# A change to a kernel

A Trainium2 kernel in raw Bass. Each change is traced through the code before it is run; then its result is given, and at the end why.

## The inputs

From the reference program:

~~~python
D_MODEL = 1024
BATCH = 1
SEQ = 1024
DEPTH = 1
DEC_BATCH = 1
DEC_SEQ = 32
PAST_LEN = 512
CHUNK = 64
D_PLE = 256
D_MIX = D_MODEL
D_A = D_MIX // 4
H_A = 4
GMLP_CHUNK = 128
D_B = D_MIX // 4
CONV_W = 3
D_C = D_MIX // 2
H_C = 4
DV_C = D_C // H_C
DK_C = DV_C // 2
GATE_RANK = 16
GATE_TAU = 16.0
D_FF = 2816
EPS = 1e-6
SPLIT_SIZES = (D_A, D_A, D_B, D_B, D_B, H_C * DK_C, H_C * DK_C, D_C, D_C, GATE_RANK)
P_TOT = sum(SPLIT_SIZES)
SPLIT_IDX = tuple(int(s) for s in np.cumsum(SPLIT_SIZES)[:-1])
kernel_name = "hybrid_streaming_gmlp_conv_gla_step"
_drawn_inputs = setup_inputs
def setup_inputs(seed: int = 0) -> dict:
    key = jax.random.key(seed)
    ks = jax.random.split(key, 32)
    def nrm(k, shape, scale=1.0):
        return jax.random.normal(k, shape, jnp.float32) * scale
    def gain(k, shape):
        return 1.0 + 0.05 * jax.random.normal(k, shape, jnp.float32)
    return {
        "x_prompt": nrm(ks[0], (BATCH, SEQ, D_MODEL)),
        "x_sample": nrm(ks[1], (DEC_BATCH, DEC_SEQ, D_MODEL)),
        "p_prompt": nrm(ks[2], (DEPTH, BATCH, SEQ, D_PLE)),
        "p_sample": nrm(ks[3], (DEPTH, DEC_BATCH, DEC_SEQ, D_PLE)),
        "state_conv": nrm(ks[4], (DEPTH, DEC_BATCH, CONV_W - 1, D_B)),
        "state_gla": nrm(ks[5], (DEPTH, DEC_BATCH, H_C, DK_C, DV_C), 0.5),
        "norm_ffn1": gain(ks[6], (DEPTH, D_MODEL)),
        "w_ffn1_gate": nrm(ks[7], (DEPTH, D_MODEL, D_FF), D_MODEL ** -0.5),
        "w_ffn1_up": nrm(ks[8], (DEPTH, D_MODEL, D_FF), D_MODEL ** -0.5),
        "w_ffn1_down": nrm(ks[9], (DEPTH, D_FF, D_MODEL), D_FF ** -0.5),
        "norm_mix": gain(ks[10], (DEPTH, D_MODEL)),
        "w_in": nrm(ks[11], (DEPTH, D_MODEL, P_TOT), D_MODEL ** -0.5),
        "w_s": nrm(ks[12], (DEPTH, H_A, GMLP_CHUNK, GMLP_CHUNK), GMLP_CHUNK ** -0.5),
        "b_s": 1.0 + 0.01 * jax.random.normal(ks[13], (DEPTH, H_A, GMLP_CHUNK), jnp.float32),
        "conv_w": nrm(ks[14], (DEPTH, CONV_W, D_B), CONV_W ** -0.5),
        "w_gate2": nrm(ks[15], (DEPTH, GATE_RANK, H_C * DK_C), GATE_RANK ** -0.5),
        "b_gate2": nrm(ks[16], (DEPTH, H_C * DK_C), 0.1),
        "gla_norm": gain(ks[17], (DEPTH, D_C)),
        "w_o": nrm(ks[18], (DEPTH, D_MIX, D_MODEL), D_MIX ** -0.5),
        "norm_ffn2": gain(ks[19], (DEPTH, D_MODEL)),
        "w_ffn2_gate": nrm(ks[20], (DEPTH, D_MODEL, D_FF), D_MODEL ** -0.5),
        "w_ffn2_up": nrm(ks[21], (DEPTH, D_MODEL, D_FF), D_MODEL ** -0.5),
        "w_ffn2_down": nrm(ks[22], (DEPTH, D_FF, D_MODEL), D_FF ** -0.5),
        "norm_ple": gain(ks[23], (DEPTH, D_MODEL)),
        "w_ple_gate": nrm(ks[24], (DEPTH, D_MODEL, D_MODEL), D_MODEL ** -0.5),
        "w_ple_proj": nrm(ks[25], (DEPTH, D_PLE, D_MODEL), D_PLE ** -0.5),
        "final_norm": gain(ks[26], (D_MODEL,)),
    }
def setup_inputs(seed=0):
    import zlib
    import numpy as np
    out = dict(_drawn_inputs(seed))
    spreads = {}
    factors = {'b_s': 8.0, 'gla_norm': 3.966, 'norm_ffn2': 3.879, 'norm_ple': 8.0}
    for name, (base, spread) in spreads.items():
        noise = np.random.default_rng([zlib.crc32(name.encode()), seed]).standard_normal(out[name].shape)
        drawn = base * np.exp(spread * noise) if base else spread * noise
        out[name] = __import__('jax').numpy.asarray(drawn.astype(out[name].dtype))
    for name, factor in factors.items():
        out[name] = (out[name] * factor).astype(out[name].dtype)
    return out
~~~

## The kernel

This version passes the check below. Parts that the changes do not touch are left out, as marked.

~~~python
from contextlib import ExitStack
import concourse.bass as bass
from concourse import mybir
P = 128
F32 = mybir.dt.float32
F32R = mybir.dt.float32r
ALU = mybir.AluOpType
ACT = mybir.ActivationFunctionType
def hybrid_trunk(nc, a, o):
    (y_prompt, y_sample, conv_prompt, gla_prompt, conv_sample, gla_sample, v_sample) = o
    depth, batch, seq, d_ple = a["p_prompt"].shape
    _, dec_batch, dec, d = a["x_sample"].shape[0:1] + a["x_sample"].shape[0:1] + a["x_sample"].shape[1:]
    assert depth == 1 and batch == 1 and dec_batch == 1
    ff = a["w_ffn1_gate"].shape[2]
    T = seq + dec
    KT = d // P
    FT = ff // P
    NB = 3
    TB = T // NB
    assert TB * NB == T and TB <= 512 and FT % 2 == 0
    NTILE = seq // P
    heads, dk, dv = a["state_gla"].shape[2:]
    L = 64
    NPAIR = heads // 2
# ... lines 25 to 30 left out
    COL_U, COL_VA, COL_B, COL_C, COL_X, COL_Q, COL_K, COL_V, COL_R = 0, 2, 4, 6, 8, 10, 12, 14, 18
# ... lines 32 to 36 left out
    HT, TQ = T // 2, T // 4
# ... lines 38 to 66 left out
    u_big = [take_unit(g) for g in g_big]
    g_r = g_big[NTILE:] + [take((SET_B, SET_A)[i % 2]) for i in range(3)]
    u_r = u_big[NTILE:] + [take_unit(g) for g in g_r[1:]]
    g_wo = [take((SET_A, SET_B)[j % 2]) for j in range(KT)]
# ... lines 71 to 77 stand in the diff
    def xg_before(norm):
        return {1: 0, 3: KT}[norm]
    NROUND = 3
    N_STATE_OUT = 9
    N_MIX_IN = GL_ROWS // rank + heads + 2
# ... lines 83 to 108 left out
    for n, (idx, only) in enumerate(order):
# ... lines 110 to 126 left out
    with ctx:
        base = (nc.sbuf_base + 63) // 64 * 64
        top = [base]
        def at(name, shape, dt=F32, offset=None):
            n = 4
            for s in shape[1:]:
                n *= s
            if offset is None:
                offset = top[0]
                top[0] += (n + 31) // 32 * 32
            return nc.alloc_sbuf_tensor_at(name, shape, dt, offset=offset)
# ... lines 138 to 144 stand in the diff
        ricol = at("ricol", [P, NTILE + 1])
        r = at("r", [P, T])
        x_at = top[0]
        x = at("x", [P, KT, T])
        late = x
        SLOT = 2 * KP * HT * 4
        OPS = top[0]
        STAGE = OPS + NPROD * SLOT
        RING = STAGE + 4 * KT * P * 4
        SPARE = RING + NPROD * 2 * KP * P * 4
        assert SPARE + 2 * KT * P * 4 + 1152 <= nc.sbuf_usable_end, (SPARE, nc.sbuf_usable_end)
# ... lines 156 to 161 left out
        WOP = 2 * KP * P * 4
# ... lines 163 to 169 left out
        wh = [at(f"wh{b}", [P, KT, P], F32R, STAGE + (2 + b) * KT * P * 4) for b in range(2)]
        wl = [at(f"wl{b}", [P, KT, P], F32R, SPARE + 1152 + b * KT * P * 4) for b in range(2)]
# ... lines 172 to 192 left out
        bias = at("bias", [P, NPAIR, P])
# ... lines 194 to 207 left out
        sq2 = at("sq2", [P, T], F32, RING + 6 * WOP)
        sq3 = [at(f"sq3{b}", [P, T], F32, OPS + (2 + b) * SLOT + HOLE) for b in range(2)]
        assert RING + 6 * WOP + T * 4 <= SPARE + P
        xh3 = at("xh3", [P, KT, T], F32R, OPS + 4 * SLOT)
        xl3 = [at("xl3a", [P, KP, T], F32R, OPS + 6 * SLOT), at("xl3b", [P, KP, T], F32R, OPS)]
        sg = at("sg", [P, T], F32, OPS + SLOT)
        top[0] = OPS + SLOT + HOLE + T * 4
        hp_hi = at("hp_hi", [P, 2, T], F32R)
        h32 = at("h32", [P, T])
        top[0] += T * 4
        hp_lo = at("hp_lo", [P, 2, T], F32R)
        wpl = at("wpl", [P, 2, d], F32R)
        tg = at("tg", [P, T])
        assert h32.manual_sbuf_range[1] <= OPS + 2 * SLOT + HOLE and top[0] <= OPS + 4 * SLOT
# ... lines 222 to 230 stand in the diff
        ws_in = st_q
        flat = mix[:].rearrange("p a b -> p (a b)")
        ZW = T + 4
        zp = flat[:, 0:2 * ZW].rearrange("p (c t) -> p c t", c=2)
        cacc = flat[:, 2 * ZW:3 * ZW - 2]
        or_tile = [at(f"or_tile{b}", [P, T], F32, RING + b * T * 4)[:, 0:seq] for b in range(2)]
        r_gate = at("r_gate", [P, T], offset=RING + 2 * T * 4)
        or_samples = at("or_samples", [P, heads, dec], F32, RING + 3 * T * 4)
        assert or_samples.manual_sbuf_range[1] <= a_t.manual_sbuf_range[1] and 3 * ZW <= 4 * T
        ps = ctx.enter_context(nc.psum_tensor("ps", [P, 8, 512], F32))
# ... lines 241 to 244 left out
        def sem(name):
            return ctx.enter_context(nc.semaphore(name))
# ... lines 247 to 357 left out
        p_lo = sem("p_lo")
        wp_hi = sem("wp_hi")
        wp_lo = sem("wp_lo")
# ... lines 361 to 378 stand in the diff
        def banks(s):
            return ps[:, SETS[s]:SETS[s] + NB, 0:TB]
        def bank_of(u, idx):
# ... lines 382 to 391 left out
        def x_block(k, t, m=None):
            cs = slice((t - 1) * HT, t * HT)
            if m is None:
# ... lines 395 to 441 left out
        def xh_of(norm, j):
            return (xh if norm == 1 else xh3)[:, j, :]
        def xl_of(norm, j):
            return xl[:, j, :] if norm == 1 else xl3[j // KP][:, j % KP, :]
        def sq_of(norm, j):
            return {1: sq1[j % 2], 2: sq2, 3: sq3[j % 2]}[norm]
        def y_out(t):
            return wpst[:, t % 2, :] if t % 4 < 2 else wst[t % 2][:].rearrange("p a b -> p (a b)")
# ... lines 450 to 452 left out
        X_BANKS = (2, 4, 0, 2, 4, 6, 2, 6, 2)
# ... lines 454 to 460 left out
        def rows_of(t):
            return slice(t * P, min(t * P + P, T))
        def rank_parts(b, m):
            return wh[b][:, :, 0:GL_ROWS].rearrange("p k (c m r) -> p k c m r", c=3, m=2)[:, :, :, m, :]
        def rank_columns(b):
            return wst[b][:, :, 0:rank].unsqueeze(2).broadcast_to([P, KT, 3, rank])
        def wait_copied(eng, n):
            by_act = sum(t < n for t in BY_ACT)
            if n > by_act:
                eng.wait_ge(xt_dve, n - by_act)
# ... lines 471 to 493 stand in the diff
            s, count = used_up(n)
            eng.wait_ge(full[s], count)
        def wait_w_pair(eng, u, n=2, i=0):
            if u == 0:
                eng.wait_ge(w0_landed[n - 1], 16)
            else:
                eng.wait_ge(wp_landed[u % 2], 16 * ((u + 1) // 2) + 16 * i)
        @block.sync
        def _(sp):
            def load(n, src, dst=None):
# ... lines 504 to 510 left out
                sp.dma_start(staged(n)[:] if dst is None else dst, src).then_inc(w_landed[b], 16)
            def column_tile(w, cs):
                return w[0, :, cs].rearrange("(k p) n -> p k n", p=P)
            def load_up(u, w, cs, i=0):
                if not (isinstance(i, int) and u + 2 * i < 2):
                    sp.wait_ge(wop_lo, nth(NPROD, u - 1, 0, i))
                sp.dma_start(wpair[u % 2][:], column_tile(w, cs)).then_inc(wp_landed[u % 2], 16)
# ... lines 518 to 536 left out
            def ffn(f, wg, wu, wd):
# ... lines 538 to 540 left out
                with sp.Fori(0, PAIRS - 1) as i:
                    cs = bass.ds(i * 2 * P + 2 * P, 2 * P)
# ... lines 543 to 557 left out
                        load_h(f, w // NQ, 0, 3)
                    load_down(u + UP_UNITS + w, wd)
                    if change:
                        load_h(f, w // NQ, 3, NPROD)
# ... lines 562 to 568 stand in the diff
            def load_x(t):
                src = a["x_prompt"][0, t * P:t * P + P, :] if t < NTILE else a["x_sample"][0]
                sp.dma_start(x_tokens(t), src).then_inc(x_in[t], 16)
            def load_first(n):
                cs = slice((n - 1) * P, n * P)
                sp.dma_start(wpair[0][:, :, cs], column_tile(ffn_w1[0], cs)).then_inc(w0_landed[n - 1], 16)
# ... lines 575 to 582 left out
            load_up(1, ffn_w1[1], slice(0, 2 * P))
# ... lines 584 to 590 left out
            tiles = [COL_VA, COL_VA + 1, COL_Q, COL_Q + 1, COL_K, COL_K + 1, COL_V, COL_V + 1,
                     COL_V + 2, COL_V + 3] + [COL_B + i for i in range(6)] + [COL_U, COL_U + 1] + \
                    [COL_R + i for i in range(heads)]
            for i, c in enumerate(tiles):
                load(u_va[0] + i, column_tile(a["w_in"], slice(c * P, c * P + P)))
                if i == 1:
# ... lines 597 to 603 left out
                    for h in range(heads):
                        sp.dma_start(bias[64 * (h % 2):64 * (h % 2) + 64, h // 2, :],
                                     a["b_s"][0, h:h + 1, :].broadcast_to([64, P])).then_inc(mix_in, 16)
# ... lines 607 to 625 left out
            for j in range(KT):
                if j == 4:
                    sp.wait_ge(state_out, 16 * N_STATE_OUT)
                    sp.wait_ge(or_full, heads + 1)
# ... lines 630 to 635 left out
                if j == 5:
                    load_up(UNITS, ffn_w2[0], slice(0, 2 * P))
            sp.wait_ge(full[g_wo[-1][0]], g_wo[-1][1] + 1)
            load_up(UNITS + 1, ffn_w2[1], slice(0, 2 * P))
# ... lines 640 to 643 left out
            for j in range(KT):
                load(u_ple[j], column_tile(a["w_ple_gate"], slice(j * P, j * P + P)))
                if j == 1:
                    sp.wait_ge(prod, made(2 * UNITS - 1, 2))
                    sp.dma_start(pnat[:, 0:NTILE, :], a["p_prompt"][0, 0].rearrange("(t p) c -> p t c", p=P)
                                 ).then_inc(p_in, 16)
                    sp.dma_start(pnat[0:dec, NTILE, :], a["p_sample"][0, 0]).then_inc(p_in, 16)
# ... lines 651 to 662 stand in the diff
                    sp.dma_start(y_sample[0], y_out(t)[P - dec:P]).then_inc(outs[t % 4], 16)
            for b in range(4):
                sp.wait_ge(outs[b], 16 * len(range(b, NTILE + 1, 4)))
            sp.wait_ge(state_out, 16 * N_STATE_OUT)
        @block.gpsimd
        def _(pool):
            def add_square(norm, j):
# ... lines 670 to 672 left out
                pool.tensor_tensor(sum_of[norm][:], sum_of[norm][:], sq_of(norm, j)[:], ALU.add
                                   ).then_inc(sq_added, 1)
            def w_sums(u, i=0):
                npair = pairs_of(u)
                m = slice(0, npair)
# ... lines 678 to 704 left out
            pool.memset(ones[:], 1.0).then_inc(ones_set, 1)
            pool.memset(eps[:], EPS).then_inc(ones_set, 1)
            pool.memset(ident[:], 0.0).then_inc(ones_set, 1)
# ... lines 708 to 788 left out
            for j in range(KT - 1):
                pool.wait_ge(ple_set, j + 1)
                pool.tensor_tensor(x[:, j, :], x[:, j, :], h32[:], ALU.add).then_inc(x_added, 1)
        @block.scalar
        def _(act):
            def split_hi(n, width=P):
# ... lines 795 to 801 left out
                if width == rank:
                    act.activation(rank_parts(b, 0), rank_columns(b), ACT.Copy).then_inc(w_hi, 1)
                else:
                    act.activation(wh[b][:], staged(n)[:], ACT.Copy).then_inc(w_hi, 1)
            def x_square(t):
# ... lines 807 to 810 left out
                act.activation(x_scratch[0:w], x_tokens(t), ACT.Square, accum_out=ss[0:w, t:t + 1]).then_inc(x_sq, 1)
# ... lines 812 to 815 left out
            def x_hi(norm, j):
                act.activation(xh_of(norm, j), x[:, j, :], ACT.Copy, scale=gain(norm, j)).then_inc(xg_hi, 1)
            def square(norm, j):
# ... lines 819 to 823 left out
                act.activation((sum_of[norm] if j == 0 else sq_of(norm, j))[:], x[:, j, :], ACT.Square,
                               scale=float(d) ** -0.5).then_inc(sq_set, 1)
            def first_norm_roots():
                act.wait_ge(x_sq, NTILE + 1)
                act.activation(rcol[:, 0:NTILE], ss[:, 0:NTILE], ACT.Sqrt, bias=eps[:], scale=1.0 / d)
                act.activation(rcol[0:dec, NTILE:NTILE + 1], ss[0:dec, NTILE:NTILE + 1], ACT.Sqrt,
                               bias=eps[0:dec], scale=1.0 / d).then_inc(rms_set, 1)
# ... lines 831 to 835 left out
            def norm_log(norm):
                act.wait_ge(r_full, norm + 1)
                act.activation(r[:, seq:T], r_sample_of(norm), ACT.Ln, bias=eps[:])
                act.activation(r[:, 0:seq].rearrange("p (b n) -> p b n", b=2),
                               ps[:, r_banks(norm):r_banks(norm) + 2, :], ACT.Ln, bias=eps[:]).then_inc(log_set, 1)
            def norm_scale(norm):
                act.wait_ge(log_set, norm)
                act.activation(r[:], r[:], ACT.Exp, scale=-0.5).then_inc(r_set, 1)
            def w_op_hi(u, idx, i=0):
                npair = pairs_of(u)
                if idx in (0, 1, 6):
                    n, k = {0: (1, 1), 1: (1, 2), 6: (2, 2)}[idx]
                    wait_w_pair(act, u, n, i)
                    src = w_block(u, n, k, npair)
                else:
                    act.wait_ge(s_sum, nth(4, u, {3: 1, 2: 2, 4: 3, 5: 4}[idx], i))
                    src = wr_raw[idx][:, 0:npair]
                if u % UNITS > 0:
                    act.wait_ge(prod, made(u - 1, idx, i))
                act.activation(wr_hi[idx][:, 0:npair], src, ACT.Copy).then_inc(wop_hi, 1)
            def x_part_hi(f, idx, m):
                k, t = {0: (1, 1), 1: (2, 1), 5: (2, 2), 7: (1, 2)}[idx]
                act.activation(x_op_hi(f, idx)[:, m, :], x_block(k, t, m), ACT.Copy,
                               scale=gain(2 * f, 2 * m + k - 1)).then_inc(xop_hi, 1)
            def y12(f, m, idx):
                act.activation(x_op_raw(f, idx)[:, m, :], x_block(1, 2, m), ACT.Copy,
                               scale=gain(2 * f, 2 * m)).then_inc(y12_set, 1)
            def t1_hi(f, m, n):
                act.wait_ge(t1_raw, n)
                act.activation(x_op_hi(f, 3)[:, m, :], x_op_raw(f, 3)[:, m, :], ACT.Copy,
                               scale=gain(2 * f, 2 * m)).then_inc(xop_hi, 1)
# ... lines 867 to 870 left out
            def t3_late_hi(m):
                act.wait_ge(t3_raw, t3_at(1, m, True))
                act.activation(x_op_hi(1, 4)[:, m, :], x_op_raw(1, 4)[:, m, :], ACT.Copy).then_inc(xop_hi, 1)
            def p_hi_round(g):
                w = min(4 * P, T - 4 * P * g)
                act.wait_ge(p_full, g + 1)
                act.activation(hp_hi[:, :, 4 * P * g:4 * P * g + w], p_ps(g)[:, :, 0:w], ACT.Copy).then_inc(p_hi, 1)
# ... lines 878 to 1056 left out
            act.activation(x_op_hi(0, 4)[:], x_op_raw(0, 4)[:], ACT.Copy).then_inc(xop_hi, 1)
# ... lines 1058 to 1083 left out
            act.activation(w2_parts, w2[0:GL_ROWS, :], ACT.Copy).then_inc(w2_set, 1)
            act.wait_ge(free[g_gl[0]], released[g_gl[0]][g_gl[1]])
            act.activation(gl_parts, gl, ACT.Copy).then_inc(gl_set, 1)
            split_hi(u_qkv[0])
            for c in range(NPAIR):
                s, use = g_z[c]
                act.wait_ge(full[s], use + 1)
                act.activation(mix[:, KE + c, :].rearrange("p (b n) -> p b n", b=NB), banks(s), ACT.Abs,
                               bias=cols[:, row_of["b_gate2"] + c:row_of["b_gate2"] + c + 1]
                               ).then_inc(z_abs, 1)
                act.wait_ge(z_abs, c + 1)
                act.activation(mix[:, KE + c, :], mix[:, KE + c, :], ACT.Exp, scale=-1.0).then_inc(z_exp, 1)
# ... lines 1096 to 1110 left out
            def mixers(p, e, w=P):
# ... lines 1112 to 1126 left out
                act.activation(wh[n % 2][:], wst[n % 2][:], ACT.Copy).then_inc(w_hi, 1)
# ... lines 1128 to 1130 left out
                act.activation(v_n[0:w, :], ps[0:w, 3, :], ACT.Copy).then_inc(v_n_set, 1)
                act.wait_ge(ln_mean, t + 1)
                act.activation(ln[0:w, 8:9], ln[0:w, 7:8], ACT.Sqrt, bias=eps[0:w]).then_inc(ln_root, 1)
# ... lines 1134 to 1147 left out
            def o_log(n):
                act.wait_ge(or_full, n + 1)
                if n == 0:
                    act.activation(or_samples[:].rearrange("p h n -> p (h n)"), ps[:, 6, 0:heads * dec], ACT.Ln,
                                   bias=eps[:]).then_inc(o_log_set, 1)
# ... lines 1153 to 1155 left out
                act.activation(or_tile[n % 2].rearrange("p (b n) -> p b n", b=2), ps[:, 6:8, :], ACT.Ln,
                               bias=eps[:]).then_inc(o_log_set, 1)
            def o_scale(n):
                act.wait_ge(o_log_set, n + 1)
                t_ = or_samples[:].rearrange("p h n -> p (h n)") if n == 0 else or_tile[n % 2]
                act.activation(t_, t_, ACT.Exp, scale=-0.5).then_inc(o_scaled, 1)
# ... lines 1162 to 1172 left out
            def y_part(k):
# ... lines 1174 to 1185 left out
                act.activation(xh[:, k, :], y_of(k), ACT.Copy).then_inc(y_hi, 1)
# ... lines 1187 to 1215 left out
            for j in range(KT):
                if 0 < j < KT - 1:
                    split_hi(u_wo[j + 1])
                if j == KT - 3:
                    act.wait_ge(state_out, 16 * N_STATE_OUT)
                    act.wait_ge(or_full, heads + 1)
# ... lines 1222 to 1258 left out
            first_sum(UNITS, 3, sr[:, 2, :])
            act.wait_ge(sq_added, (KT - 1) * 2)
            w_op_hi(UNITS, 6)
# ... lines 1262 to 1267 stand in the diff
                    p_hi_round(1)
                    act.wait_ge(p_in, 48)
                    act.activation(wph[:, :, 0:P], wpst[:, :, 0:P], ACT.Copy).then_inc(wp_hi, 1)
# ... lines 1271 to 1275 left out
                if j == 0:
                    act.activation(wph[:, :, P:d], wpst[:, :, P:d], ACT.Copy).then_inc(wp_hi, 1)
                if j < KT - 1:
                    act.wait_ge(free[SET_A], released[SET_A][g_gate[j][1]])
# ... lines 1280 to 1315 stand in the diff
                b = n % 2
                dve.wait_ge(w_hi, n + 1)
                if width == rank:
                    dve.tensor_tensor(rank_parts(b, 1), rank_columns(b), rank_parts(b, 0).bitcast(F32),
                                      ALU.subtract).then_inc(w_lo, 1)
                else:
                    dve.tensor_tensor(wl[b][:], staged(n)[:], wh[b][:].bitcast(F32), ALU.subtract
                                      ).then_inc(w_lo, 1)
            def x_lo(norm, j):
                dve.wait_ge(xg_hi, xg_before(norm) + j + 1)
                dve.scalar_tensor_tensor(xl_of(norm, j), x[:, j, :], gain(norm, j),
                                         xh_of(norm, j).bitcast(F32), ALU.mult, ALU.subtract
# ... lines 1328 to 1343 left out
            def w_op_lo(u, idx, i=0):
# ... lines 1345 to 1347 left out
                if idx in (0, 1, 6):
                    n, k = {0: (1, 1), 1: (1, 2), 6: (2, 2)}[idx]
                    src = w_block(u, n, k, npair)
                else:
                    if idx in (2, 3):
                        dve.wait_ge(s_sum, nth(4, u, 4 if idx == 2 else 2, i))
                    src = wr_raw[idx][:, m]
# ... lines 1355 to 1432 left out
            def second_sum(u, v, idx, first, i=0):
                dve.wait_ge(prod, made(u, idx, i))
                dve.wait_ge(act_rd, nth(3, v, {1: 1, 5: 2, 4: 3}[idx], i))
                dve.tensor_tensor(two(first), product_of(u, idx), two(first), ALU.add).then_inc(dve_rd, 1)
# ... lines 1437 to 1507 left out
            def h_sums(k, i=0):
# ... lines 1509 to 1511 left out
                dve.tensor_tensor(hq[:, 2, :], hq[:, 4, :], hq[:, 0, :], ALU.add).then_inc(t_set, 1)
# ... lines 1513 to 1779 left out
            def keep(use, slot):
                src = result(use)
# ... lines 1782 to 1812 left out
            for c in range(NPAIR):
# ... lines 1814 to 1819 left out
                dve.tensor_tensor_scan(mix[:, KE + c, :], reset[:], mix[:, K_ + c, :], 0.0,
                                       ALU.mult, ALU.add).then_inc(g_cum, 1)
            split_lo(u_qkv[2])
            for c in range(NPAIR):
                dve.wait_ge(e_r, 2 * c + 1)
                src = result(g_qkv[c])
# ... lines 1826 to 1829 left out
            for c in range(NPAIR):
                dve.wait_ge(e_r, 2 * c + 2)
                s, use = g_qkv[2 + c]
                src = result(g_qkv[2 + c])
# ... lines 1834 to 1849 left out
            def mixers(p, e, w=P):
# ... lines 1851 to 1868 left out
                for m in range(nblk):
                    rs = slice(L * m, min(L * m + L, w))
# ... lines 1871 to 1874 left out
                dve.reciprocal(ln[0:w, 9:10], ln[0:w, 8:9]).then_inc(ln_inv, 1)
# ... lines 1876 to 1902 left out
                dve.tensor_tensor(mix[:, VA:VA + 2, bass.ds(t * P, w)],
                                  ps[:, 3, 0:2 * P].rearrange("p (c n) -> p c n", c=2)[:, :, 0:w],
                                  bias[:, :, 0:w], ALU.add).then_inc(gm_set, 1)
# ... lines 1906 to 1921 left out
            def scale_r(h):
                src = result(g_r[h])
# ... lines 1924 to 1941 left out
            def conv(c):
                dve.wait_ge(conv_begun, c + 1)
                for m in range(1, 3):
# ... lines 1945 to 1947 left out
                    dve.scalar_tensor_tensor(cacc, zp[:, c, m:m + ZW - 2], cols[:, tap:tap + 1], cacc,
                                             ALU.mult, ALU.add).then_inc(conv_acc, 1)
# ... lines 1950 to 1972 left out
            dve.wait_ge(r_silu, heads)
# ... lines 1974 to 1977 left out
            for j in range(KT):
# ... lines 1979 to 1997 left out
                src = result(g_wo[j])
# ... lines 1999 to 2030 left out
            def p_lo_round(g):
                w = min(4 * P, T - 4 * P * g)
                cs = slice(4 * P * g, 4 * P * g + w)
                dve.wait_ge(p_hi, g + 1)
                dve.tensor_tensor(hp_lo[:, :, cs], p_ps(g)[:, :, 0:w], hp_hi[:, :, cs].bitcast(F32), ALU.subtract
                                  ).then_inc(p_lo, 1)
            def wp_part_lo(n, cs):
# ... lines 2038 to 2043 stand in the diff
                    p_lo_round(1)
                    p_lo_round(2)
                    wp_part_lo(0, slice(0, P))
# ... lines 2047 to 2052 left out
                src = result(g_gate[j])
                if j > 0:
                    dve.wait_ge(gate_sig, j)
                dve.tensor_tensor(blocks(tg[:]), src, blocks(r[:]), ALU.mult).then_inc(free[SET_A], 1)
                if j == 0:
                    wp_part_lo(1, slice(P, d))
                src = result(g_proj[j])
                dve.wait_ge(gate_sig, j + 1)
# ... lines 2061 to 2108 stand in the diff
                if use > 0:
                    pe.wait_ge(free[s], released[s][use - 1])
                else:
                    pe.wait_ge(dve_rd, drained(UNITS - 1, 6))
            def three_passes(out, w_hi_, w_lo_, x_hi_, x_lo_, blks, start, stop):
                for w_, x_ in ((w_hi_, x_hi_), (w_hi_, x_lo_), (w_lo_, x_hi_)):
                    for blk in blks:
                        last = pe.matmul(out(blk), w_, x_[:, blk * TB:blk * TB + TB],
                                         start=start and w_ is w_hi_ and x_ is x_hi_,
                                         stop=stop and w_ is w_lo_)
                return last
            def project(n, s, ready=None, hooks={}, norm=1, tell_used=False):
                pe.wait_ge(w_lo, n + 1)
                b = n % 2
                for k in range(KT):
                    if ready is not None:
# ... lines 2125 to 2278 left out
            def x_tile(t):
# ... lines 2280 to 2282 left out
                earlier = [u for u in range(t) if X_BANKS[u] == X_BANKS[t]]
                if earlier:
                    wait_copied(pe, earlier[-1] + 1)
                w = P if t < NTILE else dec
                src = x_tokens(t)
# ... lines 2288 to 2290 left out
            def rows_as_columns(n):
# ... lines 2292 to 2294 left out
                pe.transpose(ps[:, 7 if n == KT else 3, 0:n], rows[0:n, :], ident[0:n, 0:n]).then_inc(rows_t, 1)
# ... lines 2296 to 2448 left out
            def p_round(g):
# ... lines 2450 to 2453 left out
                else:
                    pe.wait_ge(p_lo, 1)
# ... lines 2456 to 2461 left out
            def ple_proj(j, blks, bank):
                for c in range(2):
                    last = three_passes(lambda blk: ps[:, bank(blk), 0:TB],
                                        wph[:, c, j * P:j * P + P], wpl[:, c, j * P:j * P + P],
                                        hp_hi[:, c, :], hp_lo[:, c, :], blks, c == 0, c == 1)
                return last
            for j in range(KT - 1):
# ... lines 2469 to 2471 left out
                project(u_ple[j], SET_A, (xg_lo, xg_before(3)) if j == 0 else None,
                        {1: lambda: p_round(0), 3: lambda: p_round(1), 5: lambda: p_round(2),
                         6: lambda: (pe.wait_ge(p_lo, 2), norm_means(3))} if j == 0 else {}, norm=3)
                if j == 0:
                    wait_free(*g_proj[0])
                    pe.wait_ge(log_set, 3)
                    pe.wait_ge(p_lo, NROUND)
                    pe.wait_ge(wp_lo, 1)
                else:
                    pe.wait_ge(ple_set, j)
                    pe.wait_ge(wp_lo, 2)
                ple_proj(j, range(NB), lambda blk: SETS[SET_B] + blk).then_inc(full[SET_B], 1)
# ... lines 2484 to 2517 stand in the diff
        "w_ffn1_gate", "w_ffn1_up", "w_ffn1_down", "norm_mix", "w_in", "w_s", "b_s", "conv_w", "w_gate2",
        "b_gate2", "gla_norm", "w_o", "norm_ffn2", "w_ffn2_gate", "w_ffn2_up", "w_ffn2_down", "norm_ple",
        "w_ple_gate", "w_ple_proj", "final_norm"]
def kernel(**inputs):
# ... lines 2522 to 2533 left out
    heads, dk, dv = inputs["state_gla"].shape[2:]
# ... lines 2535 to 2538 left out
    outs = [nc.dram_tensor(f"out_{i}", s, F32, kind="ExternalOutput").ap() for i, s in enumerate(shapes)]
# ... lines 2540 to 2542 left out
~~~

## The check

Each version is built for the chip and then run in the instruction-level simulator with its race detector on. The run must end, and the outputs must be finite and agree with the reference within bounds. A version can fail by a data race, a semaphore race, a deadlock, NaN or inf, wrong values, a read of memory that it has not written, or a refusal by the build. The simulator fills memory that was never written with NaN and refuses most reads of bytes that still belong to an earlier tile.

## Change 1, to the kernel above

~~~diff
--- before.py
+++ after.py
@@ -71,7 +71,10 @@
     u_wo = [take_unit(g) for g in g_wo]
     g_gate = [take(SET_A) for _ in range(KT)]
     g_proj = [take(SET_B, counted=False) for _ in range(KT)]
-    FIN_TILES = [range(0, TB // P), range(TB // P, 2 * TB // P), range(2 * TB // P, NTILE + 1)]
+    LAST = [slice(0, 3 * P), slice(3 * P, 6 * P), slice(6 * P, T)]
+    FIN_TILES = [range(0, 3), range(3, 6), range(6, NTILE + 1)]
+    FIN_BY_ACT = [0, 1, 3, 5, 7, NTILE]
+    FIN_BY_DVE = [2, 4, 6, NTILE]
     u_ple = [take_unit(g) for g in g_gate]
     HALF_TILES = -(-HT // P)
     BY_ACT = [1, 3, 5, 7]
@@ -138,7 +141,7 @@
         ident = at("ident", [P, P])
         ones = at("ones", [P, P])
         rows = at("rows", [P, P])
-        cols = at("cols", [P, 48])
+        cols = at("cols", [P, 56])
         eps = at("eps", [P, 1])
         ss = at("ss", [P, NTILE + 1])
         rcol = at("rcol", [P, NTILE + 1])
@@ -222,9 +225,9 @@
         pnat = at("pnat", [P, NTILE + 1, d_ple], F32, RING)
         wpst = at("wpst", [P, 2, d], F32, RING + 3 * WOP)
         wph = at("wph", [P, 2, d], F32R, RING + 5 * WOP)
-        g_final = at("g_final", [P, d], F32, RING)
-        token_scratch = at("token_scratch", [P, d], F32, RING + d * 4)
-        assert (NTILE + 1) * d_ple * 4 <= 3 * WOP and 2 * d * 4 <= 2 * WOP
+        fin_acc = at("fin_acc", [P, T], F32, RING)
+        fin_sq = at("fin_sq", [P, T], F32, RING + T * 4)
+        assert (NTILE + 1) * d_ple * 4 <= 3 * WOP and 2 * T * 4 <= 3 * WOP
         gl = mix[0:GL_ROWS, V_, :]
         gl_parts = at("gl_parts", [P, T], F32R, offset=st_a.manual_sbuf_range[0])[0:GL_ROWS]
         w2_parts = at("w2_parts", [P, 2 * P], F32R, offset=v_n.manual_sbuf_range[0])[0:GL_ROWS]
@@ -361,18 +364,18 @@
         gate_sig = sem("gate_sig")
         ple_set = sem("ple_set")
         x_added = sem("x_added")
-        gf_in = sem("gf_in")
         last_gate = sem("last_gate")
         last_proj = sem("last_proj")
         last_scaled = sem("last_scaled")
-        last_sig = sem("last_sig")
-        last_ple = sem("last_ple")
         last_added = sem("last_added")
-        fin_full = sem("fin_full")
-        fin_sq = sem("fin_sq")
+        sq_summed = sem("sq_summed")
+        sq_and_gain = sem("sq_and_gain")
+        fin_mean = sem("fin_mean")
         fin_root = sem("fin_root")
         fin_inv = sem("fin_inv")
-        fin_set = sem("fin_set")
+        fin_full = sem("fin_full")
+        fin_act = sem("fin_act")
+        fin_dve = sem("fin_dve")
         outs = [sem(f"outs{i}") for i in range(4)]
         state_out = sem("state_out")
         block = ctx.enter_context(nc.Block())
@@ -471,23 +474,38 @@
             if by_act:
                 eng.wait_ge(xt_act, by_act)
         def fin_bank(t):
-            return (6, 0, 2, 6, 0, 4, 2, 6, 0)[t]
+            return (6, 0, 2, 6, 0, 2, 6, 0, 4)[t]
         def fin_ps(t):
             return ps[:, fin_bank(t):fin_bank(t) + 2, :]
+        def fin_means(tiles):
+            return ps[:, 5, 500 + tiles[0]:500 + tiles[-1] + 1]
+        def wait_evicted(eng, t):
+            if t in FIN_BY_ACT:
+                eng.wait_ge(fin_act, FIN_BY_ACT.index(t) + 1)
+            if t in FIN_BY_DVE:
+                eng.wait_ge(fin_dve, FIN_BY_DVE.index(t) + 1)
+        def blk_of(t):
+            return min(t // 3, NB - 1)
+        def fin_columns(t):
+            if t < NTILE:
+                return slice(t * P, t * P + P)
+            return slice(T - P, T)
         def fin_row(t):
             return slice(0, P) if t < NTILE else slice(P - dec, P)
         def blocks(t):
             return t.rearrange("p (b n) -> p b n", b=NB)
         ROWS = [("norm_ffn1", KT), ("norm_mix", KT), ("norm_ffn2", KT), ("norm_ple", KT),
-                ("gla_norm", heads), ("conv_w", 6), ("state_conv", 4), ("b_gate2", 2)]
+                ("gla_norm", heads), ("conv_w", 6), ("state_conv", 4), ("b_gate2", 2), ("final_norm", KT)]
         row_of, n_rows = {}, 0
         for name, n in ROWS:
             row_of[name] = n_rows
             n_rows += n
-        assert n_rows <= 48
+        assert n_rows <= 56
         GAIN = [row_of[n] for n in ("norm_ffn1", "norm_mix", "norm_ffn2", "norm_ple")]
         def gain(norm, j):
             return cols[:, GAIN[norm] + j:GAIN[norm] + j + 1]
+        def final_gain(j):
+            return cols[:, row_of["final_norm"] + j:row_of["final_norm"] + j + 1]
         def wait_used(eng, n):
             if n < 2:
                 return
@@ -562,7 +580,9 @@
             ffn_w1 = (a["w_ffn1_gate"], a["w_ffn1_up"], a["w_ffn1_down"])
             ffn_w2 = (a["w_ffn2_gate"], a["w_ffn2_up"], a["w_ffn2_down"])
             def load_row(name, n, signal):
-                v = a[name][0] if name != "state_conv" else a[name][0, 0]
+                v = a[name]
+                if name != "final_norm":
+                    v = v[0] if name != "state_conv" else v[0, 0]
                 v = v.rearrange("w (c p) -> (w c) p", p=P) if len(v.shape) == 2 else \
                     v.rearrange("(c p) -> c p", p=P)
                 sp.dma_start(rows[row_of[name]:row_of[name] + n, :], v).then_inc(signal, 16)
@@ -651,12 +671,8 @@
                     sp.wait_ge(prod, made(2 * UNITS - 1, 4))
                     sp.dma_start(wpst[:], a["w_ple_proj"][0].rearrange("(k p) n -> p k n", p=P)
                                  ).then_inc(p_in, 16)
-                if j == 3:
-                    sp.wait_ge(p_lo, NROUND)
-                    sp.dma_start(g_final[:], a["final_norm"].rearrange("(o n) -> o n", o=1)
-                                 .broadcast_to([P, d])).then_inc(gf_in, 16)
             for t in range(NTILE + 1):
-                sp.wait_ge(fin_set, t + 1)
+                wait_evicted(sp, t)
                 if t < NTILE:
                     sp.dma_start(y_prompt[0, t * P:t * P + P, :], y_out(t)).then_inc(outs[t % 4], 16)
                 else:
@@ -1262,6 +1278,14 @@
             t4_hi(1)
             first_gate_end(1)
             ffn_rest(1)
+            def final_square(j):
+                act.wait_ge(x_added, j + 1)
+                if j == 0:
+                    act.wait_ge(p_lo, NROUND)
+                if j > 1:
+                    act.wait_ge(sq_summed, j - 1)
+                act.activation(fin_acc[:] if j == 0 else fin_sq[:], x[:, j, :], ACT.Square, scale=float(d) ** -0.5)
+                act.activation(x[:, j, :], x[:, j, :], ACT.Copy, scale=final_gain(j)).then_inc(sq_and_gain, 1)
             for j in range(KT):
                 if j == 0:
                     p_hi_round(0)
@@ -1280,36 +1304,51 @@
                     if j > 0:
                         act.wait_ge(ple_set, j)
                     act.activation(sg[:], tg[:], ACT.Sigmoid).then_inc(gate_sig, 1)
+                if j > 0:
+                    final_square(j - 1)
             def last_sigmoid(blk):
-                cs = slice(blk * TB, blk * TB + TB)
+                cs = LAST[blk]
                 if blk == 0:
                     act.wait_ge(ple_set, KT - 1)
                 act.wait_ge(last_scaled, blk + 1)
-                act.activation(sg[:, cs], tg[:, cs], ACT.Sigmoid).then_inc(last_sig, 1)
-            def token_square(t):
+                act.activation(sg[:, cs], tg[:, cs], ACT.Sigmoid).then_inc(gate_sig, 1)
+            def last_square(blk):
+                if blk == 0:
+                    act.wait_ge(sq_summed, KT - 2)
+                act.wait_ge(last_added, 2 * blk + 1)
+                act.activation(fin_sq[:, LAST[blk]], x[:, KT - 1, LAST[blk]], ACT.Square, scale=float(d) ** -0.5
+                               ).then_inc(sq_and_gain, 1)
+            def y_rows(t):
                 rs = fin_row(t)
                 act.wait_ge(fin_full, t + 1)
-                if t > 0:
-                    act.wait_ge(fin_sq, t)
-                act.activation(token_scratch[rs], fin_ps(t)[rs], ACT.Square, accum_out=ss[rs, t:t + 1]
-                               ).then_inc(fin_sq, 1)
-            def token_root(t):
-                rs = fin_row(t)
-                act.wait_ge(fin_sq, t + 1)
-                act.activation(rcol[rs, t:t + 1], ss[rs, t:t + 1], ACT.Sqrt, bias=eps[rs], scale=1.0 / d
+                act.wait_ge(fin_inv, blk_of(t) + 1)
+                if t > 3:
+                    act.wait_ge(outs[t % 4], 16 * (t // 4))
+                if t < NTILE:
+                    act.activation(y_out(t)[rs].rearrange("p (b n) -> p b n", b=2), fin_ps(t)[rs], ACT.Copy,
+                                   scale=ricol[rs, t:t + 1]).then_inc(fin_act, 1)
+                else:
+                    act.activation(y_out(t)[rs, d // 2:d], ps[rs, fin_bank(t) + 1, :], ACT.Copy,
+                                   scale=ricol[rs, t:t + 1]).then_inc(fin_act, 1)
+            def y_root(blk):
+                tiles = FIN_TILES[blk]
+                act.wait_ge(fin_mean, blk + 1)
+                act.activation(rcol[:, tiles[0]:tiles[-1] + 1], fin_means(tiles), ACT.Sqrt, bias=eps[:]
                                ).then_inc(fin_root, 1)
             last_sigmoid(0)
+            last_square(0)
             last_sigmoid(1)
-            for t in FIN_TILES[0]:
-                token_square(t)
-            for t in FIN_TILES[0]:
-                token_root(t)
-            token_square(FIN_TILES[1][0])
+            last_square(1)
+            y_root(0)
+            y_rows(0)
+            y_rows(1)
             last_sigmoid(2)
-            for t in range(FIN_TILES[1][0], NTILE):
-                token_root(t)
-                token_square(t + 1)
-            token_root(NTILE)
+            y_root(1)
+            last_square(2)
+            y_rows(3)
+            y_root(2)
+            for t in (5, 7, NTILE):
+                y_rows(t)
         @block.vector
         def _(dve):
             def split_lo(n, width=P):
@@ -2038,6 +2077,11 @@
                 dve.wait_ge(wp_hi, n + 1)
                 dve.tensor_tensor(wpl[:, :, cs], wpst[:, :, cs], wph[:, :, cs].bitcast(F32), ALU.subtract
                                   ).then_inc(wp_lo, 1)
+            def final_square_added(j):
+                dve.wait_ge(sq_and_gain, j + 1)
+                if j > 1:
+                    dve.wait_ge(sq_summed, j - 1)
+                dve.tensor_tensor(fin_acc[:], fin_acc[:], fin_sq[:], ALU.add).then_inc(sq_summed, 1)
             for j in range(KT):
                 if j == 0:
                     p_lo_round(0)
@@ -2061,48 +2105,66 @@
                 if j > 0:
                     dve.wait_ge(x_added, j)
                 dve.tensor_tensor(blocks(h32[:]), src, blocks(sg[:]), ALU.mult).then_inc(ple_set, 1)
+                if j > 1:
+                    final_square_added(j - 1)
             def last_gate_scaled(blk):
-                cs = slice(blk * TB, blk * TB + TB)
+                cs = LAST[blk]
                 dve.wait_ge(last_gate, blk + 1)
                 if blk == 0:
                     dve.wait_ge(gate_sig, KT - 1)
-                dve.tensor_tensor(tg[:, cs], ps[:, 2 * blk, 0:TB], r[:, cs], ALU.mult
+                dve.tensor_tensor(tg[:, cs], ps[:, 2 * blk, 0:cs.stop - cs.start], r[:, cs], ALU.mult
                                   ).then_inc(last_scaled, 1)
             def last_tile_added(blk):
-                cs = slice(blk * TB, blk * TB + TB)
+                cs = LAST[blk]
                 dve.wait_ge(last_proj, blk + 1)
-                dve.wait_ge(last_sig, blk + 1)
+                dve.wait_ge(gate_sig, KT + blk)
                 if blk == 0:
                     dve.wait_ge(x_added, KT - 1)
-                dve.tensor_tensor(h32[:, cs], ps[:, 2 * blk + 1, 0:TB], sg[:, cs], ALU.mult
-                                  ).then_inc(last_ple, 1)
-                dve.wait_ge(last_ple, blk + 1)
+                dve.tensor_tensor(h32[:, cs], ps[:, 2 * blk + 1, 0:cs.stop - cs.start], sg[:, cs], ALU.mult
+                                  ).then_inc(ple_set, 1)
+                dve.wait_ge(ple_set, KT + blk)
                 dve.tensor_tensor(x[:, KT - 1, cs], x[:, KT - 1, cs], h32[:, cs], ALU.add
                                   ).then_inc(last_added, 1)
-            def y_inverse(t):
-                rs = fin_row(t)
-                dve.wait_ge(fin_root, t + 1)
-                dve.reciprocal(ricol[rs, t:t + 1], rcol[rs, t:t + 1]).then_inc(fin_inv, 1)
+                dve.wait_ge(last_added, 2 * blk + 1)
+                dve.tensor_scalar(h32[:, cs], x[:, KT - 1, cs], final_gain(KT - 1), None, ALU.mult
+                                  ).then_inc(last_added, 1)
+            def last_square_added(blk):
+                cs = LAST[blk]
+                dve.wait_ge(sq_and_gain, KT + blk)
+                dve.tensor_tensor(fin_acc[:, cs], fin_acc[:, cs], fin_sq[:, cs], ALU.add).then_inc(sq_summed, 1)
+            def y_inverse(blk):
+                tiles = FIN_TILES[blk]
+                cs = slice(tiles[0], tiles[-1] + 1)
+                dve.wait_ge(fin_root, blk + 1)
+                dve.reciprocal(ricol[:, cs], rcol[:, cs]).then_inc(fin_inv, 1)
             def y_rows(t):
                 rs = fin_row(t)
-                dve.wait_ge(fin_inv, t + 1)
+                dve.wait_ge(fin_full, t + 1)
+                dve.wait_ge(fin_inv, blk_of(t) + 1)
                 if t > 3:
                     dve.wait_ge(outs[t % 4], 16 * (t // 4))
-                dve.scalar_tensor_tensor(y_out(t)[rs].rearrange("p (b n) -> p b n", b=2), fin_ps(t)[rs],
-                                         ricol[rs, t:t + 1], g_final[rs].rearrange("p (b n) -> p b n", b=2),
-                                         ALU.mult, ALU.mult).then_inc(fin_set, 1)
-            for blk in range(NB):
-                last_gate_scaled(blk)
-                last_tile_added(blk)
-                if blk == 1:
-                    dve.wait_ge(gf_in, 16)
-                    for t in FIN_TILES[0]:
-                        y_inverse(t)
-                    for t in FIN_TILES[0]:
-                        y_rows(t)
-            for t in range(FIN_TILES[1][0], NTILE + 1):
-                y_inverse(t)
-                y_rows(t)
+                if t < NTILE:
+                    dve.tensor_scalar(y_out(t)[rs].rearrange("p (b n) -> p b n", b=2), fin_ps(t)[rs],
+                                      ricol[rs, t:t + 1], None, ALU.mult).then_inc(fin_dve, 1)
+                else:
+                    dve.tensor_scalar(y_out(t)[rs, 0:d // 2], ps[rs, fin_bank(t), :],
+                                      ricol[rs, t:t + 1], None, ALU.mult).then_inc(fin_dve, 1)
+            last_gate_scaled(0)
+            last_tile_added(0)
+            final_square_added(KT - 2)
+            last_square_added(0)
+            last_gate_scaled(1)
+            last_tile_added(1)
+            last_square_added(1)
+            y_inverse(0)
+            y_rows(2)
+            last_gate_scaled(2)
+            last_tile_added(2)
+            y_inverse(1)
+            y_rows(4)
+            y_inverse(2)
+            y_rows(6)
+            y_rows(NTILE)
         @block.tensor
         def _(pe):
             def wait_free(s, use):
@@ -2484,34 +2546,60 @@
             def out_tile(t):
                 earlier = [u for u in range(t) if fin_bank(u) == fin_bank(t)]
                 if earlier:
-                    pe.wait_ge(fin_set, earlier[-1] + 1)
-                t0 = t * P if t < NTILE else T - P
+                    wait_evicted(pe, earlier[-1])
+                if t == 0:
+                    pe.wait_ge(sq_and_gain, KT - 1)
+                pe.wait_ge(last_added, 2 * blk_of(t) + 2)
                 for j in range(KT):
-                    last = pe.transpose(fin_ps(t)[:, j // 4, j % 4 * P:j % 4 * P + P], x[:, j, t0:t0 + P],
-                                        ident[:])
+                    src = x[:, j, fin_columns(t)] if j < KT - 1 else h32[:, fin_columns(t)]
+                    last = pe.transpose(fin_ps(t)[:, j // 4, j % 4 * P:j % 4 * P + P], src, ident[:])
                 last.then_inc(fin_full, 1)
+            def mean_squares(blk):
+                if blk < NB - 1:
+                    pe.wait_ge(sq_summed, KT - 2 + blk + 1)
+                else:
+                    pe.wait_ge(sq_and_gain, KT + blk)
+                for t in FIN_TILES[blk]:
+                    out = fin_means([t])
+                    last = pe.matmul(out, fin_acc[:, fin_columns(t)], ones[:, 0:1], start=True, stop=blk < NB - 1)
+                    if blk == NB - 1:
+                        last = pe.matmul(out, fin_sq[:, fin_columns(t)], ones[:, 0:1], start=False, stop=True)
+                last.then_inc(fin_mean, 1)
+            def last_passes(blk, bank, w_hi_, w_lo_, x_hi_, x_lo_, start, stop):
+                cs = LAST[blk]
+                for w_, x_ in ((w_hi_, x_hi_), (w_hi_, x_lo_), (w_lo_, x_hi_)):
+                    last = pe.matmul(ps[:, bank, 0:cs.stop - cs.start], w_, x_[:, cs],
+                                     start=start and w_ is w_hi_ and x_ is x_hi_, stop=stop and w_ is w_lo_)
+                return last
             wait_free(*g_gate[KT - 1])
             n = u_ple[KT - 1]
             pe.wait_ge(w_lo, n + 1)
             for blk in range(NB):
                 for k in range(KT):
                     if blk == NB - 1 and k == KT // 2:
-                        pe.wait_ge(last_added, blk)
-                        out_tile(FIN_TILES[1][0])
-                    last = three_passes(lambda blk: ps[:, 2 * blk, 0:TB], wh[n % 2][:, k, :], wl[n % 2][:, k, :],
-                                        xh_of(3, k), xl_of(3, k), (blk,), k == 0, k == KT - 1)
+                        mean_squares(1)
+                        out_tile(2)
+                    last = last_passes(blk, 2 * blk, wh[n % 2][:, k, :], wl[n % 2][:, k, :],
+                                       xh_of(3, k), xl_of(3, k), k == 0, k == KT - 1)
                 last.then_inc(last_gate, 1)
                 if blk == 0:
                     pe.wait_ge(ple_set, KT - 1)
-                ple_proj(KT - 1, (blk,), lambda blk: 2 * blk + 1).then_inc(last_proj, 1)
-                if blk > 0:
-                    if blk == 1:
-                        pe.wait_ge(x_added, KT - 1)
-                    pe.wait_ge(last_added, blk)
-                    for t in FIN_TILES[blk - 1][blk - 1:]:
-                        out_tile(t)
-            pe.wait_ge(last_added, NB)
-            for t in FIN_TILES[NB - 1]:
+                if blk == NB - 1:
+                    pe.wait_ge(fin_root, 1)
+                for c in range(2):
+                    last = last_passes(blk, 2 * blk + 1, wph[:, c, d - P:d], wpl[:, c, d - P:d],
+                                       hp_hi[:, c, :], hp_lo[:, c, :], c == 0, c == 1)
+                last.then_inc(last_proj, 1)
+                if blk == 1:
+                    mean_squares(0)
+                    out_tile(0)
+                    out_tile(1)
+            for t in FIN_TILES[1]:
+                out_tile(t)
+            mean_squares(2)
+            for t in FIN_TILES[2]:
+                if t == NTILE:
+                    pe.wait_ge(fin_root, NB)
                 out_tile(t)
     return nc
 _INS = ["x_prompt", "x_sample", "p_prompt", "p_sample", "state_conv", "state_gla", "norm_ffn1",
~~~

### Trace

1. Hunks in order.
 - `LAST` becomes 384/384/288 columns. `FIN_TILES` becomes 0-2, 3-5, 6-8. Evictions are shared between ScalarE and VectorE.
 - `cols` grows to 56. `g_final` and `token_scratch` give way to `fin_acc` and `fin_sq` in `RING`.
 - Semaphores are renamed and added. `fin_bank` changes, and `fin_means` is bank 5, columns 500-508.
 - `final_norm` becomes rows of `ROWS`, with a branch in `load_row`. The `gf_in` load goes.
 - ScalarE gains `final_square`, `last_square`, `y_rows` and `y_root`.
 - VectorE gains the square sums and the scaling of `h32`, and its own `y_rows` changes.
 - TensorE gains `mean_squares` and `last_passes`.

2. Sizes. T = 1056, KT = 8, NTILE = 8. `WOP` is 4096 bytes if `KP` is 4. `fin_acc` and `fin_sq` take 8448 bytes, under 12288, so they stop below `wpst`. They overlay `pnat` (9216 bytes). The first write waits `act.wait_ge(p_lo, NROUND)`, which follows the last p transposes and therefore the last `pnat` reads. The rows total 32+4+6+4+2+8 = 56, which fits. `cols` grows 32 bytes; the total against the limit cannot be formed. The calls that load and transpose the new rows lie in omitted lines, though `load_row` handles the one-dimensional `final_norm`.

3. Square sums. Does `fin_sq` get overwritten early?
 - `final_square(0)` writes `fin_acc`; `final_square(1)` writes `fin_sq` and brings `sq_and_gain` to 2. `final_square_added(1)` waits for 2 and makes `sq_summed` 1.
 - `final_square(2)` waits for 1. For j=6, `final_square` waits for 5.
 - The separate `final_square_added(KT - 2)` waits for 7 and makes 6. This fits a VectorE loop that ends its work at j=6; the line ending it is omitted.
 - `last_square(0)` waits for `sq_summed` 6 and raises `sq_and_gain` to 8, which `last_square_added(0)` awaits. It makes 7, the value in `mean_squares(0)`. The second block makes 8, the value in `mean_squares(1)`.
 - Block 2 is not summed on VectorE. TensorE adds `fin_acc` and `fin_sq` after `sq_and_gain` 10. The counts agree.

4. Values. Squares are taken before the `Copy` with `final_gain(j)` rescales x in place. Both are on ScalarE's FIFO and the signal sits on the later one. For the last row, x keeps the unscaled value and `h32` receives the scaled one after `last_added` 1, 3 or 5. `out_tile` waits for 2, 4 or 6. Tile 8 spans columns 928-1055, inside block 2. The root of mean square plus eps, then the reciprocal, then the row scale, gives the norm. The arithmetic closes.

5. Output tiles. Banks are 6/7, 0/1, 2/3, 6/7, 0/1, 2/3, 6/7, 0/1, 4/5. Tile 1 follows the drain of block 0 by `last_added` 2. Tile 2 overwrites banks 2/3 and its own wait is only 2, but `mean_squares(1)` directly before it waits for `sq_summed` 8, issued after block 1's reads. Tiles 3, 4 and 5 await evictions of 0, 1 and 2. Tile 8 awaits `last_added` 6 and `fin_root` 3; ScalarE then reads bank 5 and VectorE bank 4. No pair here is open.

6. Progress.
 - `y_root(0)` gets `fin_mean` 1 from TensorE after block 1. VectorE reaches `y_rows(2)` after `y_inverse(0)`, while tile 2 needs only `sq_summed` 8.
 - `last_gate` 3 then frees sigmoid 2. `y_root(1)` already has `fin_mean` 2. `last_square(2)` gives 10, `mean_squares(2)` gives `fin_mean` 3, and `y_rows(3)` frees tile 6.
 - VectorE's tile 4 and ScalarE's tile 5 need the first output DMAs, which SyncE issues in tile order. For tile 8 both wait `outs[0]` at 32. No cycle appears.

7. Bank 5 has three users. Is every access by two engines ordered? The Trainium skill's PSUM page says two engines on one bank and quadrant collide whatever the columns, reads against reads included.
 - `mean_squares(0)` writes 500-502 and `y_root(0)` reads them. `mean_squares(1)` writes 503-505 after `sq_summed` 8. The source of 8 is `last_square_added(1)`, which depends on `last_square(1)`, placed before `y_root(0)`. Nothing makes `mean_squares(1)` wait for `fin_root` 1. That write and that read are unordered.
 - The `pe.wait_ge(fin_root, 1)` stands later, before block 2's projection, and so comes after the write just named.

8. Block 2's projection writes bank 5, columns 0-287, once `fin_root` is 1. `y_root(1)` reads bank 5 columns 503-505 and sits after `last_sigmoid(2)`, which needs `last_scaled` 3 and hence `last_gate` 3. TensorE starts the projection right after signalling `last_gate` 3. Nothing makes it wait for `fin_root` 2. The projection may be running when the root reads.

9. The same root against VectorE: `last_tile_added(2)` waits for `last_proj` 3 and `gate_sig` 10, then reads bank 5. `y_root(1)` is the ScalarE instruction directly after the sigmoid that raised `gate_sig` to 10. Both may start together on one bank, on all partitions.

10. Does any data get lost besides? A `start=True` in bank 5 clears only written-bits, and each mean is complete or is followed at once by its own accumulating matmul. `mean_squares(2)` follows `last_square(2)`, after `y_root(1)`, so that pair is ordered. The values survive; what remains open is the bank sharing.

11. Forecast. Counts, values and progress close on the printed lines. Three pairs in bank 5 stay unordered: `mean_squares(1)` with `y_root(0)`, the block 2 projection with `y_root(1)`, and `last_tile_added(2)` with `y_root(1)`. Their columns are disjoint, so the fault is a bank conflict only, and it depends on the check judging by bank. The likeliest first failure is a data race on bank 5.

Verdict before the run: it fails with a data race (chance of passing: 42 in 100).

### Result

The version failed with a data race.

~~~text
PsumBankConflict: PSUM bank conflict (core 0): PE WRITE(ps) and the earlier Activation READ(ps) both use PSUM bank 5, partitions 0-31, and nothing orders them: the earlier instruction is Activation instruction #1019 and engine PE is only synchronized with Activation instructions through #1018.
Prior Instruction I-2438 : ACT Activation wait:S[fin_mean]>=1 out=[dt.float32@rcol_55_set:[[9, 128], [1, 3]]] in=[dt.float32@ps_set+3060:[[4096, 128], [1, 3]], dt.float32@eps_53_set:[[1, 128], [1, 1]], 1, 0] func=ActivationFunctionType.Sqrt  update:S[fin_root]++1
Current Instruction I-14980 :  PE Matmult wait:S[sq_summed]>=8 out=[dt.float32@ps_set+3063:[[4096, 128], [1, 1]]] in=[dt.float32@ones_50_set:[[128, 128], [1, 1]], dt.float32@fin_acc_156_set+384:[[1056, 128], [1, 128]]] start_tensor_calc=True stop_tensor_calc=True tile_size=(128, 128) tile_position=(0, 0) 
~~~

## Trying a fix

Step 7 found it: PE instruction I-14980 is `mean_squares(1)`, waiting only on `sq_summed` 8; Activation I-2438, #1019, is `y_root(0)`. PE needs `fin_root` 1 before that write. Steps 8 and 9 need `fin_root` 2 before block 2's projection, which also orders VectorE's read.

~~~diff
--- before.py
+++ after.py
@@ -2578,4 +2578,5 @@
                 for k in range(KT):
                     if blk == NB - 1 and k == KT // 2:
+                        pe.wait_ge(fin_root, 1)
                         mean_squares(1)
                         out_tile(2)
@@ -2586,5 +2587,5 @@
                     pe.wait_ge(ple_set, KT - 1)
                 if blk == NB - 1:
-                    pe.wait_ge(fin_root, 1)
+                    pe.wait_ge(fin_root, 2)
                 for c in range(2):
                     last = last_passes(blk, 2 * blk + 1, wph[:, c, d - P:d], wpl[:, c, d - P:d],
~~~

Every bank 5 write now follows the preceding root's read, and `last_proj` 3 carries that order to `last_tile_added(2)`. No cycle arises: `y_root(0)` needs only `fin_mean` 1, and `y_root(1)` needs `fin_mean` 2 and, through the sigmoid, `last_gate` 3, all raised before the corresponding wait. The remaining risk is a fault the first one hid, such as the loading of `final_norm` rows in left-out lines. Chance of passing: 86 in 100.

The patched version passed the check.

The run confirms that the two waits together cure the conflict; neither wait was tested alone, and the patched version was not run on a chip. The second wait rules out any overlap of block 2's projection with the last scaling, sigmoid and `y_root(1)`. The forecast's "`y_root(0)` needs only `fin_mean` 1" names its own wait; `last_square(1)`, ahead of it on ScalarE, also needs `last_added` 3.

## Why change 1 failed

The rule is in the Trainium skill's PSUM page: two engines on one bank and quadrant must be ordered, whatever the columns. An order that reaches only `last_square(1)`, the instruction ahead of the root on ScalarE, leaves the root's read open.

Before the change the root read `ss` in SBUF, filled by ScalarE's own `accum_out`, so the final norm kept no mean in a PSUM bank that TensorE writes.

A chip would be at risk too: the page records `PSUM_COLLISION` and wrong data in colliding reads. Whether the two overlap in time was not run.

The trace in hindsight. The forecast was right. Step 7 decided it, naming the exact pair and the missing `fin_root` order.

Step 10, "The values survive", holds for the written-bits that it examines; on a chip it does not hold if the accesses overlap, since the PSUM page says colliding reads mostly get wrong data. Step 11, "it depends on the check judging by bank", named a real doubt: the stated check does not mention banks, and only the result shows that it counts a PSUM bank conflict as a data race.

Steps 8 and 9 named two further pairs with `y_root(1)`, both open in the code and neither in the message. The patched version orders both, and no run tested them apart from the first pair. Step 2 assumed `KP` is 4, and step 3 leaned on an omitted loop line.

To carry over. When engines share a PSUM bank, even in disjoint columns, list every engine's accesses to it by 32-partition quadrant, and find the wait or chain of waits that orders each pair by two different engines in one quadrant, reads against reads included. A count that traces back only to the reader's preceding instruction does not cover the read itself.
